# A change to a kernel

A Trainium2 kernel in raw Bass for eight cores. Each change is traced through the code before it is run; then its result is given, and at the end why.

## The reference

~~~python
import jax, jax.numpy as jnp
from jax import lax
import numpy as np
D_MODEL = 1024
BATCH = 8
SEQ = 2048
DEPTH = 2
GRID_W = 64
CTX_LEN = 256
N_HEADS = 8
HEAD_DIM = 64
ATTN_W = N_HEADS * HEAD_DIM
CONV_W = 512
CONV_K = 3
NA_ROWS = 8
NA_COLS = 16
D_FF = 2816
N_EXPERTS = 8
TOP_K = 2
N_DENSE = (DEPTH + 1) // 2
N_MOE = DEPTH // 2
PROJ_W = 3 * ATTN_W + 3 * CONV_W
EPS = 1e-6
NEG_INF = -1e30
kernel_name = "hybrid_natten_shortconv_moe_dit_block"
def rmsnorm(x, g):
    xf = x.astype(jnp.float32)
    y = xf * lax.rsqrt(jnp.mean(xf * xf, axis=-1, keepdims=True) + EPS)
    return y.astype(x.dtype) * g
def modulate(x, g, shift, scale):
    return rmsnorm(x, g) * (1 + scale) + shift
def heads(t):
    return t.reshape(*t.shape[:-1], N_HEADS, HEAD_DIM)
def split_proj(p):
    a, cw = ATTN_W, CONV_W
    q = p[..., :a]
    k = p[..., a:2 * a]
    v = p[..., 2 * a:3 * a]
    bg = p[..., 3 * a:3 * a + cw]
    cg = p[..., 3 * a + cw:3 * a + 2 * cw]
    u = p[..., 3 * a + 2 * cw:]
    return q, k, v, bg, cg, u
def neighbourhood_attention(q, k, v, k_ctx, v_ctx, rpb):
    b, s, h, dh = q.shape
    rows = s // GRID_W
    kh = min(NA_ROWS, rows)
    scale = dh ** -0.5
    q = q.reshape(b, rows, GRID_W, h, dh)
    k = k.reshape(b, rows, GRID_W, h, dh)
    v = v.reshape(b, rows, GRID_W, h, dh)
    r = jnp.arange(rows)
    row_start = jnp.clip(r - kh // 2, 0, rows - kh)
    key_rows = row_start[:, None] + jnp.arange(kh)[None, :]
    k_rows = k[:, key_rows]
    v_rows = v[:, key_rows]
    col = jnp.arange(GRID_W)
    col_start = jnp.clip(col - NA_COLS // 2, 0, GRID_W - NA_COLS)
    in_win = (col[None, :] >= col_start[:, None]) & (col[None, :] < col_start[:, None] + NA_COLS)
    dr = key_rows - r[:, None]
    dc = jnp.clip(col[None, :] - col[:, None], -(NA_COLS - 1), NA_COLS - 1)
    bias = rpb[:, (dr + NA_ROWS - 1)[:, None, :, None], (dc + NA_COLS - 1)[None, :, None, :]]
    s_loc = jnp.einsum('brchd,briwhd->bhrciw', q, k_rows).astype(jnp.float32) * scale + bias[None].astype(jnp.float32)
    s_loc = jnp.where(in_win[:, None, :], s_loc, NEG_INF)
    s_ctx = jnp.einsum('brchd,blhd->bhrcl', q, k_ctx).astype(jnp.float32) * scale
    n_loc = kh * GRID_W
    p = jax.nn.softmax(jnp.concatenate([s_loc.reshape(b, h, rows, GRID_W, n_loc), s_ctx], axis=-1), axis=-1).astype(v.dtype)
    p_loc = p[..., :n_loc].reshape(b, h, rows, GRID_W, kh, GRID_W)
    p_ctx = p[..., n_loc:]
    o = jnp.einsum('bhrciw,briwhd->brchd', p_loc, v_rows) + jnp.einsum('bhrcl,blhd->brchd', p_ctx, v_ctx)
    return o.reshape(b, s, h * dh)
def context_attention(q, k, v):
    b, l, h, dh = q.shape
    s = jnp.einsum('blhd,bmhd->bhlm', q, k).astype(jnp.float32) * (dh ** -0.5)
    p = jax.nn.softmax(s, axis=-1).astype(v.dtype)
    return jnp.einsum('bhlm,bmhd->blhd', p, v).reshape(b, l, h * dh)
def short_conv(u, bg, cg, w_conv):
    s = u.shape[1]
    z = jnp.pad(cg * u, ((0, 0), (CONV_K // 2, CONV_K // 2), (0, 0)))
    y = z[:, 0:s] * w_conv[0]
    for tap in range(1, CONV_K):
        y = y + z[:, tap:tap + s] * w_conv[tap]
    return bg * y
def merge_branches(h, y_attn, y_conv, w_attn_out, w_conv_out, w_gate, b_gate, w_out):
    gates = jax.nn.sigmoid(h @ w_gate + b_gate)
    merged = gates[..., :D_MODEL] * (y_attn @ w_attn_out) + gates[..., D_MODEL:] * (y_conv @ w_conv_out)
    return merged @ w_out
def swiglu(h, wg, wu, wd):
    return (jax.nn.silu(h @ wg) * (h @ wu)) @ wd
def moe_swiglu(h, w_router, w_exp_gate, w_exp_up, w_exp_down):
    logits = (h @ w_router).astype(jnp.float32)
    top_val, top_idx = lax.top_k(logits, TOP_K)
    top_p = jax.nn.softmax(top_val, axis=-1)
    combine = jnp.einsum('...k,...ke->...e', top_p, jax.nn.one_hot(top_idx, N_EXPERTS, dtype=jnp.float32)).astype(h.dtype)
    y = combine[..., 0:1] * swiglu(h, w_exp_gate[0], w_exp_up[0], w_exp_down[0])
    for e in range(1, N_EXPERTS):
        y = y + combine[..., e:e + 1] * swiglu(h, w_exp_gate[e], w_exp_up[e], w_exp_down[e])
    return y
def setup_inputs(seed: int = 0) -> dict:
    key = jax.random.key(seed)
    ks = jax.random.split(key, 26)
    f32 = jnp.float32
    D = D_MODEL
    def nrm(k, shape, scale):
        return jax.random.normal(k, shape, f32) * scale
    return {
        "x": nrm(ks[0], (BATCH, SEQ, D), 1.0),
        "c": nrm(ks[1], (BATCH, D), 1.0),
        "ctx": nrm(ks[2], (BATCH, CTX_LEN, D), 1.0),
        "c_ctx": nrm(ks[3], (D,), 1.0),
        "w_ada": nrm(ks[4], (DEPTH, D, 6 * D), 0.5 * D ** -0.5),
        "b_ada": nrm(ks[5], (DEPTH, 6 * D), 0.02),
        "norm_mix": 1.0 + nrm(ks[6], (DEPTH, D), 0.02),
        "norm_ffn": 1.0 + nrm(ks[7], (DEPTH, D), 0.02),
        "w_in": nrm(ks[8], (DEPTH, D, PROJ_W), D ** -0.5),
        "w_conv": nrm(ks[9], (DEPTH, CONV_K, CONV_W), CONV_K ** -0.5),
        "rpb": nrm(ks[10], (DEPTH, N_HEADS, 2 * NA_ROWS - 1, 2 * NA_COLS - 1), 0.2),
        "w_attn_out": nrm(ks[11], (DEPTH, ATTN_W, D), ATTN_W ** -0.5),
        "w_conv_out": nrm(ks[12], (DEPTH, CONV_W, D), CONV_W ** -0.5),
        "w_gate": nrm(ks[13], (DEPTH, D, 2 * D), D ** -0.5),
        "b_gate": nrm(ks[14], (DEPTH, 2 * D), 0.02),
        "w_out": nrm(ks[15], (DEPTH, D, D), D ** -0.5),
        "w_ffn_gate": nrm(ks[16], (N_DENSE, D, D_FF), D ** -0.5),
        "w_ffn_up": nrm(ks[17], (N_DENSE, D, D_FF), D ** -0.5),
        "w_ffn_down": nrm(ks[18], (N_DENSE, D_FF, D), D_FF ** -0.5),
        "w_router": nrm(ks[19], (N_MOE, D, N_EXPERTS), D ** -0.5),
        "w_exp_gate": nrm(ks[20], (N_MOE, N_EXPERTS, D, D_FF), D ** -0.5),
        "w_exp_up": nrm(ks[21], (N_MOE, N_EXPERTS, D, D_FF), D ** -0.5),
        "w_exp_down": nrm(ks[22], (N_MOE, N_EXPERTS, D_FF, D), D_FF ** -0.5),
        "norm_final": 1.0 + nrm(ks[23], (D,), 0.02),
    }
def reference(x, c, ctx, c_ctx, w_ada, b_ada, norm_mix, norm_ffn, w_in, w_conv, rpb,
              w_attn_out, w_conv_out, w_gate, b_gate, w_out, w_ffn_gate, w_ffn_up, w_ffn_down,
              w_router, w_exp_gate, w_exp_up, w_exp_down, norm_final):
    s_lat = x.shape[1]
    cond_lat = jax.nn.silu(c)
    cond_ctx = jax.nn.silu(c_ctx)
    for l in range(DEPTH):
        last = l == DEPTH - 1
        mod_lat = (cond_lat @ w_ada[l] + b_ada[l])[:, None, :]
        mod_ctx = cond_ctx @ w_ada[l] + b_ada[l]
        sh1, sc1, g1, sh2, sc2, g2 = jnp.split(mod_lat, 6, axis=-1)
        sh1c, sc1c, g1c, sh2c, sc2c, g2c = jnp.split(mod_ctx, 6, axis=-1)
        h = modulate(x, norm_mix[l], sh1, sc1)
        hc = modulate(ctx, norm_mix[l], sh1c, sc1c)
        q, k, v, bg, cg, u = split_proj(h @ w_in[l])
        if last:
            kv_c = hc @ w_in[l][:, ATTN_W:3 * ATTN_W]
            k_c, v_c = kv_c[..., :ATTN_W], kv_c[..., ATTN_W:]
        else:
            q_c, k_c, v_c, bg_c, cg_c, u_c = split_proj(hc @ w_in[l])
        y_attn = neighbourhood_attention(heads(q), heads(k), heads(v), heads(k_c), heads(v_c), rpb[l])
        y_conv = short_conv(u, bg, cg, w_conv[l])
        x = x + g1 * merge_branches(h, y_attn, y_conv, w_attn_out[l], w_conv_out[l], w_gate[l], b_gate[l], w_out[l])
        if not last:
            yc_attn = context_attention(heads(q_c), heads(k_c), heads(v_c))
            yc_conv = short_conv(u_c, bg_c, cg_c, w_conv[l])
            ctx = ctx + g1c * merge_branches(hc, yc_attn, yc_conv, w_attn_out[l], w_conv_out[l], w_gate[l], b_gate[l], w_out[l])
        h = modulate(x, norm_ffn[l], sh2, sc2)
        if not last:
            h = jnp.concatenate([h, modulate(ctx, norm_ffn[l], sh2c, sc2c)], axis=1)
        if l % 2 == 0:
            y = swiglu(h, w_ffn_gate[l // 2], w_ffn_up[l // 2], w_ffn_down[l // 2])
        else:
            y = moe_swiglu(h, w_router[l // 2], w_exp_gate[l // 2], w_exp_up[l // 2], w_exp_down[l // 2])
        x = x + g2 * y[:, :s_lat]
        if not last:
            ctx = ctx + g2c * y[:, s_lat:]
    return rmsnorm(x, norm_final)
~~~

## The kernel

This version passes the check below. Parts that the changes do not touch are left out, as marked.

~~~python
from contextlib import ExitStack
import numpy as np
import concourse.bass as bass
import concourse.mybir as mybir
from concourse.bass_utils import run_bass_kernel_spmd
F32 = mybir.dt.float32
BF16 = mybir.dt.bfloat16
I32 = mybir.dt.int32
AF = mybir.ActivationFunctionType
ALU = mybir.AluOpType
AX = mybir.AxisListType
D = 1024
S_LAT = 2048
L_CTX = 256
T_ALL = S_LAT + L_CTX
DFF = 2816
NE = 8
NV = 304
TILES = [(0, 512), (512, 512), (1024, 512), (1536, 512), (2048, 256)]
NEG = -1e30
NJ = 22
BIG = 1048576.0
GR = [(0, 3), (3, 3), (6, 3), (9, 3), (12, 3), (15, 3), (18, 2), (20, 2)]
WO_GROUPS = [(0, 3), (3, 3), (6, 2)]
HALVES = [[[0, 1], [2, 3, 4]], [[0, 1], [2, 3]]]
TL_ALL = [0, 1, 2, 3, 4]
class Sig:
    def __init__(self, nc, stack, book, name, step=1):
        self.sem = stack.enter_context(nc.semaphore("s_" + name))
        self.n = 0
        self.step = step
        self.old = book.get(name)
        self.new = {}
        book[name] = self.new
    def tick(self, *key):
        self.n += self.step
        self.new[key] = self.n
        return self.step
    def at(self, *key):
        if self.old is None:
            return self.new.get(key, 1)
        return self.old[key]
    def total(self):
        return max(self.old.values()) if self.old else 1
class Eng:
    def __init__(self, e):
        self.e = e
        self.seen = {}
    def wait_ge(self, sig, *key):
        v = sig.at(*key)
        if self.seen.get(sig, 0) < v:
            self.e.wait_ge(sig.sem, v)
            self.seen[sig] = v
    def wait_all(self, sig):
        v = sig.total()
        if self.seen.get(sig, 0) < v:
            self.e.wait_ge(sig.sem, v)
            self.seen[sig] = v
BT = 128
NB = 39
NP = 11
ND = 3
NV3 = 3 * NB
RC = {}
_o = 0
for _n, _w in (("wdesc", 8), ("thr", 128), ("bio", NB), ("sio", NP), ("pio", 1), ("seg", 128), ("iota", 128), ("bth", NB + 1), ("tok", 16), ("dump", 2), ("ust", 128)):
    RC[_n] = (_o, _w)
    _o += _w
NRC = _o
NRCS = NRC - 128
class Arena:
    def __init__(self, nc):
        self.nc = nc
        self.lo = 16512
        self.hi = 229344
    def take(self, name, shape, dt, hi=False):
        size = 4 if dt in (F32, I32) else 2
        for d in shape[1:]:
            size *= d
        size = (size + 31) // 32 * 32
        if hi:
            self.hi -= size
            off = self.hi
        else:
            off = self.lo
            self.lo += size
        if self.lo > self.hi:
            raise ValueError(f"sbuf: {name} {self.lo} {self.hi}")
        return self.nc.alloc_sbuf_tensor_at("s_" + name, shape, dt, offset=off)
class Space:
    pass
def v3(t, a):
    return t.rearrange("p (a b) -> p a b", a=a)
def loc(i, b):
    return NP + i if i < ND and b % 2 else i
def units_of(l):
    u = [(r * 64, min(max(r - 4, 0), 24)) for r in range(32)]
    if l == 0:
        u += [(S_LAT + c * 64, None) for c in range(4)]
    return u
def chunks_of(rsr):
    ch = []
    if rsr is not None:
        if rsr % 2 == 0:
            ch = [(64 + j * 128, 128, rsr // 2 + j) for j in range(4)]
        else:
            ch = [(j * 128, 128, (rsr - 1) // 2 + j) for j in range(4)]
            ch.append((512, 64, (rsr - 1) // 2 + 4))
    return ch + [(576, 128, 16), (704, 128, 17)]
def steps(g, n=1):
    for _ in range(n):
        if g is None or next(g, "END") == "END":
            return
def x_ready(e, K, l, n, k, ti):
    if n == 1:
        e.wait_ge(K.xwo, l, k, ti)
    elif l == 0:
        e.wait_all(K.ldx)
    else:
        e.wait_ge(K.xff, len(GR) - 1, k, ti)
def pe_program(K, pe):
    t = pe.e
    def group(bank, n, lhs, rhs, k=8):
        for i in range(k):
            ins = t.matmul(bank[:, :n], lhsT=lhs(i), rhs=rhs(i), start=(i == 0), stop=(i == k - 1))
        return ins
    def norm(l, n, tiles):
        for ti in tiles:
            N = TILES[ti][1]
# ... lines 130 to 149 left out
    def mod1():
        for m in range(48):
            pe.wait_ge(K.ldada1[m % 8], m)
            slab = v3(K.ada1_t[m % 8][:], 8)
            for k in range(8):
                ins = t.matmul(K.banks[5][:, 2 * m:2 * m + 2], lhsT=slab[:, k, :], rhs=K.condS[:, 2 * k:2 * k + 2], start=(k == 0), stop=(k == 7))
            ins.then_inc(K.mod1.sem, K.mod1.tick(m))
            yield
    def row_bcast(name, b0):
        for h in range(2):
            if h == 0 and name == "abc":
                pe.wait_ge(K.cvb)
            pe.wait_ge(*K.bank_freed[(name, h)])
            for k4 in range(4):
                pe.wait_ge(K.dg, name, h * 4 + k4)
                ins = t.matmul(K.banks[b0 + h][:, k4 * 128:(k4 + 1) * 128], lhsT=K.onesf[:], rhs=K.dg_t[k4 % 2][:], start=True, stop=True)
                ins.then_inc(K.rb.sem, K.rb.tick(name, h * 4 + k4))
# ... lines 167 to 187 left out
    for l in range(2):
# ... lines 189 to 203 left out
        for hp in range(4):
# ... lines 205 to 215 left out
            for ti in TL_ALL:
                N = TILES[ti][1]
# ... lines 218 to 237 left out
            for s in range(-3, nU + 1):
# ... lines 239 to 248 left out
                if 0 <= u < nU:
                    q0, rsr = units[u]
                    S = K.S_t[u % 2]
# ... lines 252 to 284 left out
        for j in range(4):
# ... lines 286 to 288 left out
            for ti in tl_q:
                N = TILES[ti][1]
# ... lines 291 to 368 left out
        for gi, (j0, G) in enumerate(GR):
# ... lines 370 to 374 left out
            for ix in range(6):
                if ix < 5:
                    ti = ix
                    N = TILES[ti][1]
# ... lines 379 to 394 left out
                if ix >= 1:
                    ti = ix - 1
                    N = TILES[ti][1]
# ... lines 398 to 413 left out
    pe.wait_all(K.ldust)
    t.matmul(K.banks[0][:, 0:128], lhsT=K.ust_t[:], rhs=K.Ab, start=True, stop=False)
    t.matmul(K.banks[0][:, 0:128], lhsT=K.onesb[:], rhs=K.Sx, start=False, stop=True).then_inc(K.rk.sem, K.rk.tick())
    for q in range(4):
        pe.wait_ge(K.rmap, q)
        if q == 0:
            pe.wait_ge(K.rt, "slot")
        for c in range(8):
            ins = t.matmul(K.banks[4][:, 0:NV3], lhsT=K.mA[q % 2][:, c * 128:(c + 1) * 128], rhs=K.mR[q % 2][:, c, :], start=(q == 0 and c == 0), stop=(q == 3 and c == 7))
        ins.then_inc(K.mapm.sem, K.mapm.tick(q))
    K.bank_freed[("g2", 0)] = K.bank_freed[("g2", 1)] = (K.rt, "slot")
    row_bcast("g2", 2)
    K.bank_freed[("nf", 0)] = (K.rbev, "g2", 0)
    K.bank_freed[("nf", 1)] = (K.rbev, "g2", 1)
    row_bcast("nf", 2)
    def rows_t(b):
        pe.wait_ge(K.ldh[b % 2], b)
        if b > 0:
            pe.wait_ge(K.hbc, b - 1)
        for k in range(8):
            ins = t.transpose(out=K.ptb[1][:, k * 128:(k + 1) * 128], in_=K.hrow[b % 2][:, k * 128:(k + 1) * 128], identity=K.identb[:])
        ins.then_inc(K.htp.sem, K.htp.tick(b))
    def gate_up(s):
        b, i = divmod(s, NP)
        if i == 0:
            pe.wait_ge(K.hbc, b)
        if s >= 3:
            pe.wait_ge(K.eab, s - 3)
        elif s == 2:
            pe.wait_ge(K.rbev, "g2", 0)
        if b == 0:
            pe.wait_ge(K.ldw1[i])
        else:
            pe.wait_ge(K.ldw[loc(i, b)], b)
        w = v3(K.W[loc(i, b)][:, 0:4096], 8)
        for k in range(8):
            ins = t.matmul(K.banks[s % 3][:, :], lhsT=K.hbT[b % 2][:, k * 128:(k + 1) * 128], rhs=w[:, k, :], start=(k == 0), stop=(k == 7))
        ins.then_inc(K.eg.sem, K.eg.tick(s))
    def act_t(s):
        pe.wait_ge(K.eab, s)
        if s >= 2:
            pe.wait_ge(K.ecp, s - 2)
        for j in range(2):
            ins = t.transpose(out=K.etb[s % 2][:, j * 128:(j + 1) * 128], in_=K.eact[s % 3][:, j * 128:(j + 1) * 128], identity=K.identb[:])
        ins.then_inc(K.etp.sem, K.etp.tick(s))
    def down(s):
        b, i = divmod(s, NP)
        pe.wait_ge(K.ecp, s)
        if i == 0 and b > 0:
            pe.wait_ge(K.eys, b - 1)
        for j in range(2):
            for h in range(2):
                o = 4096 + j * 1024 + h * 512
                ins = t.matmul(K.accs[h][:, :], lhsT=K.eacT[s % 3][:, j * 128:(j + 1) * 128], rhs=K.W[loc(i, b)][:, o:o + 512],
                               start=(i == 0 and j == 0), stop=(i == NP - 1 and j == 1))
        ins.then_inc(K.ed.sem, K.ed.tick(s))
# ... lines 470 to 480 left out
def act_program(K, act):
# ... lines 482 to 536 left out
    def row_bcast(name, dst, b0):
        for h in range(2):
            act.wait_ge(K.rb, name, h * 4 + 3)
            a.activation(out=dst[:, h * 512:(h + 1) * 512], in_=K.banks[b0 + h][:, :], func=AF.Copy).then_inc(K.rbev.sem, K.rbev.tick(name, h))
# ... lines 541 to 544 left out
    for l in range(2):
# ... lines 546 to 604 left out
        for hi, hf in enumerate(HALVES[l]):
# ... lines 606 to 608 left out
            for m in range(8):
                for ti in hf:
                    N = TILES[ti][1]
# ... lines 612 to 631 left out
        for gi, (j0, G) in enumerate(GR):
            for ti in TL_ALL:
                N = TILES[ti][1]
# ... lines 635 to 654 left out
    def rows_copy(b):
        act.wait_ge(K.htp, b)
        if b >= 2:
            act.wait_ge(K.eg, (b - 1) * NP - 1)
        a.activation(out=K.hbT[b % 2][:], in_=K.ptb[1][:, :], func=AF.Copy).then_inc(K.hbc.sem, K.hbc.tick(b))
    act.wait_all(K.ldhx)
    for i in range(2):
        act.wait_all(K.stx[i])
    rows_copy(0)
    for s in range(NB * NP + 1):
# ... lines 665 to 677 left out
        if i == 5 and b + 1 < NB:
            rows_copy(b + 1)
    act.wait_all(K.scat)
    for c in range(1, 16, 2):
        a.dma_start(out=K.xb[c][:], in_=K.xk_d[c * 128:(c + 1) * 128, :]).then_inc(K.ldxb[c].sem, K.ldxb[c].tick(c))
    sst = K.sst
    for c in range(16):
# ... lines 685 to 693 left out
def dve_program(K, dve):
# ... lines 695 to 709 left out
    def mod_finish(l, bank):
        v.tensor_tensor(out=K.modsb[:, l * 96:(l + 1) * 96], in0=bank[:, 0:96], in1=K.vecs[:, 16 + l * 96:16 + (l + 1) * 96], op=ALU.add).then_inc(
            K.modw.sem, K.modw.tick(l))
        dve.wait_ge(K.modw, l)
        for n in range(2):
            no = (208 if n == 0 else 224) + l * 8
            for w in range(2):
                ins = v.scalar_tensor_tensor(out=K.am4[:, l, n, :, w], in0=K.mod4[:, l, 1 + 3 * n, :, w], scalar=1.0, in1=K.vecs[:, no:no + 8], op0=ALU.add, op1=ALU.mult)
                if (n, w) != (1, 1):
                    ins.then_inc(K.modw.sem, K.modw.tick(l, n, w))
                else:
                    ins.then_inc(K.modv.sem, K.modv.tick(l))
    def row_bcast(name, col):
        for k in range(8):
            if k >= 2:
                dve.wait_ge(K.rb, name, k - 2)
            elif name in ("shbc", "nf"):
                dve.wait_ge(K.rb, "abc" if name == "shbc" else "g2", 6 + k)
            v.tensor_scalar(out=K.dg_t[k % 2][:], in0=K.identf[:], scalar1=col(k), scalar2=None, op0=ALU.mult).then_inc(K.dg.sem, K.dg.tick(name, k))
    def tok_norm(cs):
        for c in cs:
# ... lines 731 to 738 left out
            if c > 0:
                dve.wait_ge(K.htk, c - 1)
            v.scalar_tensor_tensor(out=K.tnw[:, :], in0=K.xstg[i][:], scalar=rsc, in1=K.abc[:], op0=ALU.mult, op1=ALU.mult).then_inc(K.tkn.sem, K.tkn.tick(c))
            yield
            dve.wait_ge(K.tkn, c)
# ... lines 744 to 754 left out
    for l in range(2):
# ... lines 756 to 780 left out
        for hp in range(4):
# ... lines 782 to 791 left out
            for s in range(-3, nU + 1):
                u = s + 2
                if 0 <= u < nU:
                    lo = 0 if units[u][1] is not None else 512
                    dve.wait_ge(K.sc, l, hp, u)
                    if u >= 3:
                        dve.wait_ge(K.exd, l, hp, u - 3)
                    v.tensor_reduce(out=K.nmx[u % 3][:], in_=K.S_t[u % 2][:, lo:768], axis=AX.X, op=ALU.max, negate=True).then_inc(K.mx.sem, K.mx.tick(l, hp, u))
                if 0 <= s < nU:
                    n = len(chunks_of(units[s][1]))
                    dve.wait_ge(K.tp, l, hp, s)
                    if s >= 2:
                        dve.wait_ge(K.ov, l, hp, s - 2)
                    v.tensor_copy(out=K.PTs[s % 2][:, 0:n * 128], in_=K.ptb[s % 2][:, 0:n * 128]).then_inc(K.ptc.sem, K.ptc.tick(l, hp, s))
                u = s + 1
                if 0 <= u < nU:
# ... lines 808 to 875 left out
        def residual(gi, ti):
            t0, N = TILES[ti]
            w = 0 if ti < 4 else 1
            for m in range(8):
                dve.wait_ge(K.fd, gi, m, ti)
                if gi > 0:
                    dve.wait_ge(K.xff, gi - 1, m, ti)
                v.scalar_tensor_tensor(out=K.xT[:, m, t0:t0 + N], in0=K.banks[K.bank_of[("fd", gi, m, ti)]][:, :N], scalar=K.modv_t(0, 5, m, w),
                                       in1=K.xT[:, m, t0:t0 + N], op0=ALU.mult, op1=ALU.add).then_inc(K.xff.sem, K.xff.tick(gi, m, ti))
# ... lines 885 to 911 left out
    def done(ins, *key):
        ins.then_inc(K.rt.sem, K.rt.tick(*key))
        dve.wait_ge(K.rt, *key)
    def first_max(src, msk, nm):
        done(v.tensor_reduce(out=ex[0], in_=src, axis=AX.X, op=ALU.max), nm, 0)
        done(v.tensor_tensor(out=tt, in0=src, in1=ex[0].unsqueeze(2).to_broadcast([128, 16, 8]), op=ALU.is_equal), nm, 1)
        done(v.tensor_tensor(out=tt, in0=tt, in1=rcv("wdesc").unsqueeze(1).to_broadcast([128, 16, 8]), op=ALU.mult), nm, 2)
        done(v.tensor_reduce(out=ex[1], in_=tt, axis=AX.X, op=ALU.max), nm, 3)
        done(v.tensor_tensor(out=msk, in0=tt, in1=ex[1].unsqueeze(2).to_broadcast([128, 16, 8]), op=ALU.is_equal), nm, 4)
# ... lines 921 to 964 left out
    done(v.tensor_copy(out=K.gidx[:], in_=mp[:, 0:NB]), "gidx")
    dmp = rcv("dump")
    done(v.tensor_scalar(out=K.mG[:, 0, 0:NB], in0=mp[:, 2 * NB:3 * NB], scalar1=dmp[:, 0:1], scalar2=dmp[:, 1:2], op0=ALU.mult, op1=ALU.add), "dump")
    done(v.tensor_tensor(out=K.sidx[:], in0=K.mG[:, 0, 0:NB], in1=mp[:, 0:NB], op=ALU.add), "sidx")
    done(v.tensor_copy(out=K.sprob[:], in_=mp[:, NB:2 * NB]), "sprob")
# ... lines 970 to 986 left out
    wix = K.widx[:].rearrange("p (b j) -> p b j", b=NB)
    for (bb, j0, j1) in ((b2, 0, ND), (b1, ND, NP)):
        ins = v.scalar_tensor_tensor(out=wix[:, :, j0:j1], in0=bb.unsqueeze(2).to_broadcast([128, NB, j1 - j0]), scalar=rcv("pio"),
                                     in1=rcv("sio")[:, j0:j1].unsqueeze(1).to_broadcast([128, NB, j1 - j0]), op0=ALU.add, op1=ALU.add)
    done(ins, "widx")
    row_bcast("g2", lambda k: K.modv_t(1, 5, k, 0))
    row_bcast("nf", lambda k: K.vcol(240 + k))
    done(v.tensor_copy(out=K.sprob[:], in_=K.sprob[:]), "end")
    for i in range(2):
        dve.wait_all(K.stx[i])
    def evac(b):
        dve.wait_ge(K.ed, b * NP + NP - 1)
        if b == 0:
            dve.wait_ge(K.rbev, "nf", 1)
        if b >= 2:
            dve.wait_ge(K.scat, b - 2)
        for h in range(2):
            ins = v.scalar_tensor_tensor(out=K.yst[b % 2][:, h * 512:(h + 1) * 512], in0=K.accs[h][:, :], scalar=K.sprob[:, b:b + 1], in1=K.abc[:, h * 512:(h + 1) * 512],
                                         op0=ALU.mult, op1=ALU.mult)
        ins.then_inc(K.eys.sem, K.eys.tick(b))
    for s in range(NB * NP):
        b, i = divmod(s, NP)
        dve.wait_ge(K.esl, s)
        if s >= 3:
            dve.wait_ge(K.etp, s - 3)
        v.tensor_tensor(out=K.eact[s % 3][:], in0=K.esil[s % 3][:], in1=K.banks[s % 3][:, 256:512], op=ALU.mult).then_inc(K.eab.sem, K.eab.tick(s))
        if i == 1 and b > 0:
# ... lines 1014 to 1022 left out
def pool_program(K, pool):
    p = pool.e
    p.dma_start(out=K.identb[:], in_=K.ident_d).then_inc(K.ldidb.sem, K.ldidb.tick())
    for cb in range(12):
        if cb >= 3:
            pool.wait_ge(K.mod0, cb - 3)
        p.dma_start(out=K.ada_t[cb % 3][:], in_=K.wada_d[0, cb]).then_inc(K.ldada[cb % 3].sem, K.ldada[cb % 3].tick(cb))
    def ring(l, j):
        sig = K.ldring[l][j % 2]
        if j in (0, 1):
            if l == 0:
                pool.wait_ge(K.modv, 0)
            else:
                pool.wait_all(K.fd)
        elif j <= 5:
            if j - 2 < 4:
                pool.wait_ge(K.proj, l, j - 2, "v", 4)
        elif j < 10:
            pool.wait_ge(K.cp, l, j - 6, "u", TL_ALL[-2] if l else 4)
        else:
            jj = j - 2 - 8
            hi, r = divmod(jj, 11)
            hf = HALVES[l][hi]
            if r < 8:
                pool.wait_ge(K.mg, l, r, hf[-1], 1, "y")
            else:
                m0, cnt = WO_GROUPS[r - 8]
                pool.wait_ge(K.wo, l, m0 + cnt - 1, hf[-1])
        src = j if j < 8 else 8 + (j - 8) % 11
        if src < 16:
            p.dma_start(out=K.ring_t[l][j % 2][:], in_=K.wmix_d[l, src]).then_inc(sig.sem, sig.tick(j))
        else:
            w = 8 * WO_GROUPS[src - 16][1] * 128
            p.dma_start(out=K.ring_t[l][j % 2][:, 0:w], in_=K.wmix_d[l, src][:, 0:w]).then_inc(sig.sem, sig.tick(j))
    def cast(n):
        for i in range(K.ncast, min(K.ncast + n, 2 * NE * NP)):
            p.dma_start(out=K.wb_d[i * 64:(i + 1) * 64, :], in_=K.wexp_d[i * 64:(i + 1) * 64, :]).then_inc(K.cst.sem, K.cst.tick(i))
            K.ncast = i + 1
    def slab1(m):
        if m >= 48:
            return
        sig = K.ldada1[m % 8]
        if m >= 8:
            pool.wait_ge(K.mod1, m - 8)
        else:
            pool.wait_ge(K.modv, 0)
        p.dma_start(out=K.ada1_t[m % 8][:], in_=K.wada1_d[m]).then_inc(sig.sem, sig.tick(m))
    for l in range(2):
        for j in range(2):
            ring(l, j)
        if l == 0:
            for m in range(8):
                slab1(m)
            for hp in range(4):
                ring(0, hp + 2)
                for m in range(12):
                    slab1(12 * hp + 8 + m)
                    cast(1)
        else:
            for j in range(2, 6):
                ring(l, j)
                cast(12)
        for j in range(6, 30):
            ring(l, j)
            cast(1)
        if l == 1:
            break
        pool.wait_ge(K.wo, 0, 7, 4)
        pool.wait_ge(K.xwo, 0, 7, 4)
        for job in range(24):
            gi, i = divmod(job, 3)
            G = GR[gi][1]
            if job >= 6:
                if i < 2:
                    pool.wait_ge(K.fg, GR[gi - 2][0] + GR[gi - 2][1] - 1, 4, "u")
                else:
                    pool.wait_ge(K.fd, gi - 2, 7, 4)
            w = 8 * G * 128 if i < 2 else G * 1024
            sig = K.ldff[job % 6]
            p.dma_start(out=K.ff_t[job % 6][:, 0:w], in_=K.wffn_d[gi, i][:, 0:w]).then_inc(sig.sem, sig.tick(job))
            if job >= 6:
                cast(3)
        p.dma_start(out=K.ust_t[:], in_=K.rc_d[:, NRCS:NRC]).then_inc(K.ldust.sem, K.ldust.tick())
    bnd = p.to_reg(S_LAT + 127)
    bndw = p.to_reg(NE * NP * 128 - 1)
    def rows(b):
        if b >= 2:
            pool.wait_ge(K.htp, b - 2)
        p.indirect_dma_start(out=K.hrow[b % 2][:], out_offset=None, in_=K.hx_d, in_offset=bass.IndirectOffsetOnAxis(ap=K.gidx[:, b:b + 1], axis=0),
                             bounds_check=bnd, oob_is_err=False).then_inc(K.ldh[b % 2].sem, K.ldh[b % 2].tick(b))
    def weights(b, i):
        if i < ND:
            if b >= 2:
                pool.wait_ge(K.ed, (b - 2) * NP + i)
        else:
            pool.wait_ge(K.ed, (b - 1) * NP + i)
        sig, prev = K.ldw[loc(i, b)], b - 2 if i < ND else b - 1
        if prev <= 0:
            pool.wait_ge(K.ldw1[loc(i, b)])
        else:
            pool.wait_ge(sig, prev)
        p.indirect_dma_start(out=K.W[loc(i, b)][:], out_offset=None, in_=K.wb_d, in_offset=bass.IndirectOffsetOnAxis(ap=K.widx[:, b * NP + i:b * NP + i + 1], axis=0),
                             bounds_check=bndw, oob_is_err=False).then_inc(sig.sem, sig.tick(b))
    def scatter(b):
        pool.wait_ge(K.eys, b)
        if b > 0:
            pool.wait_ge(K.scat, b - 1)
        else:
            pool.wait_ge(K.rt, "sidx")
        p.indirect_dma_start(out=K.xk_d, out_offset=bass.IndirectOffsetOnAxis(ap=K.sidx[:, b:b + 1], axis=0), in_=K.yst[b % 2][:], in_offset=None,
                             bounds_check=bnd, oob_is_err=True, compute_op=ALU.add).then_inc(K.scat.sem, K.scat.tick(b))
    pool.wait_ge(K.rt, "gidx")
    pool.wait_all(K.ldhx)
    rows(0)
    rows(1)
    pool.wait_ge(K.rt, "widx")
    for i in range(2):
        pool.wait_all(K.stx[i])
    pool.wait_all(K.stz)
    for b in range(NB):
        if b + 1 < NB:
            for i in range(ND):
                weights(b + 1, i)
        if 1 <= b < NB - 1:
            rows(b + 1)
        if b >= 1:
            scatter(b - 1)
        if b + 1 < NB:
            for i in range(ND, NP):
                weights(b + 1, i)
    scatter(NB - 1)
def first_weights(K, sp, n):
    i = n if n < NP else n - NP
    sp.e.dma_start(out=K.W[n][:], in_=K.wb_d[i * 128:(i + 1) * 128, :]).then_inc(K.ldw1[n].sem, K.ldw1[n].step)
def sp_program(K, sp):
    s = sp.e
    s.dma_start(out=K.vecs[:], in_=K.vecs_d).then_inc(K.ldvec.sem, K.ldvec.tick())
    s.dma_start(out=K.identf[:], in_=K.ident_d).then_inc(K.ldidf.sem, K.ldidf.tick())
    for k in range(8):
        s.dma_start(out=K.xT[:, k, 0:S_LAT], in_=K.xT_d[k * 128:(k + 1) * 128, :]).then_inc(K.ldx.sem, K.ldx.tick(k, 0))
        s.dma_start(out=K.xT[:, k, S_LAT:T_ALL], in_=K.ctxT_d[k * 128:(k + 1) * 128, :]).then_inc(K.ldx.sem, K.ldx.tick(k, 1))
    sp.wait_ge(K.const, 3)
    s.dma_start(out=K.xk_d[S_LAT:S_LAT + 128, :].rearrange("p (a b) -> p a b", a=4), in_=K.zt[:].unsqueeze(1).to_broadcast([128, 4, 256])).then_inc(K.stz.sem, K.stz.tick())
    for l in range(2):
        if l == 1:
            sp.wait_all(K.fd)
            s.dma_start(out=K.wr_t[:], in_=K.wr_d).then_inc(K.ldwr.sem, K.ldwr.tick())
            s.dma_start(out=K.rc_t[:], in_=K.rc_d[:, 0:NRCS]).then_inc(K.ldrc.sem, K.ldrc.tick())
        else:
            sp.wait_ge(K.modv, 0)
        s.dma_start(out=K.maskt[l][:], in_=K.mask_d[:, 0:64]).then_inc(K.ldmask.sem, K.ldmask.tick(l))
        for hp in range(4):
            if hp > 0:
                sp.wait_ge(K.bias, l, hp - 1)
            s.dma_start(out=K.biasf[l][:], in_=K.bias_d[l][:, hp * 960:(hp + 1) * 960]).then_inc(K.ldbias.sem, K.ldbias.tick(l, hp))
    def store_h(c):
        sp.wait_ge(K.htk, c)
        s.dma_start(out=K.hx_d[c * 128:(c + 1) * 128, :], in_=K.htok(c)).then_inc(K.ldhx.sem, K.ldhx.tick(c))
    for c in range(16):
        if c == 8:
            sp.wait_all(K.wo)
            sp.wait_all(K.mr)
            sp.wait_all(K.cst)
            for i in range(5):
                first_weights(K, sp, i)
        sp.wait_ge(K.xs, c, 1)
        s.dma_start(out=K.xk_d[c * 128:(c + 1) * 128, :], in_=K.xstg[c % 2][:]).then_inc(K.stx[c % 2].sem, K.stx[c % 2].tick(c))
        if c > 0:
            store_h(c - 1)
    store_h(15)
    sp.wait_ge(K.xt, 15, 1)
    sp.wait_ge(K.lgm, 15)
    for i in range(5, NP):
        first_weights(K, sp, i)
    sp.wait_ge(K.rt, "end")
    sp.wait_all(K.mapm)
    sp.wait_all(K.ldhx)
    sp.wait_ge(K.ldh[1], 1)
    for i in range(NP, NP + ND):
        first_weights(K, sp, i)
    sp.wait_all(K.scat)
    for c in range(0, 16, 2):
        s.dma_start(out=K.xb[c][:], in_=K.xk_d[c * 128:(c + 1) * 128, :]).then_inc(K.ldxb[c].sem, K.ldxb[c].tick(c))
    for c in range(16):
        sp.wait_ge(K.ob, c)
        s.dma_start(out=K.out_d[c * 128:(c + 1) * 128, :], in_=K.obt[c % 8][:]).then_inc(K.stout[c % 8].sem, K.stout[c % 8].tick(c))
    for i in range(8):
        sp.wait_all(K.stout[i])
def emit(book):
    nc = bass.Bass("TRN2", target_bir_lowering=False)
    K = Space()
    def din(name, shape):
        return nc.dram_tensor(name, shape, F32, kind="ExternalInput").ap()
    K.xT_d = din("xT", [D, S_LAT])
    K.ctxT_d = din("ctxT", [D, L_CTX])
    K.vecs_d = din("vecs", [128, NV])
    K.ident_d = din("ident", [128, 128])
    K.mask_d = din("mask", [128, 15 * 64])
    K.bias_d = din("biasT", [2, 128, 4 * 15 * 64])
    K.wr_d = din("wr", [128, 64])
    K.wada_d = din("wada", [2, 12, 128, 4096])
    K.wada1_d = din("wadaL1", [48, 128, 1024])
    K.wmix_d = din("wmix", [2, 19, 128, 3072])
    K.wffn_d = din("wffn", [8, 3, 128, 3072])
    K.wexp_d = din("wexp", [NE * NP * 128, 6144])
    K.rc_d = din("rc", [128, NRC])
    K.out_d = nc.dram_tensor("out", [S_LAT, D], F32, kind="ExternalOutput").ap()
    K.wb_d = nc.dram_tensor("wexpb", [NE * NP * 128, 6144], BF16).ap()
    K.hx_d = nc.dram_tensor("htok", [S_LAT, D], BF16).ap()
    K.xk_d = nc.dram_tensor("xtok", [S_LAT + 128, D], F32).ap()
    K.ncast = 0
    K.bank_of, K.proj_freed, K.mg_freed, K.bank_freed, K.zhist, K.mr_hist, K.si_hist, K.last_norm = {}, {}, {}, {}, {}, [], [], None
    with ExitStack() as ctx:
        A = Arena(nc)
        K.xT = A.take("xT", [128, 8, T_ALL], F32, hi=True)
        xoff = A.hi
        K.hT = A.take("hT", [128, 8 * T_ALL], BF16, hi=True)
        hoff = A.hi
        def hv(k, ti):
            t0, N = TILES[ti]
            return K.hT[:, t0 * 8 + k * N:t0 * 8 + (k + 1) * N]
        K.hv = hv
        K.vecs = A.take("vecs", [128, NV], F32)
        K.modsb = A.take("modsb", [128, 192], F32)
        K.amod = A.take("amod", [128, 64], F32)
        K.condS = A.take("condS", [128, 16], BF16)
        K.identf = A.take("identf", [128, 128], F32)
        K.identb = A.take("identb", [128, 128], BF16)
        K.onesb = A.take("onesb", [128, 128], BF16)
        K.onesf = A.take("onesf", [128, 128], F32)
        K.epst = A.take("epst", [128, 1], F32)
        sqoff = A.lo
        K.sqw = A.take("sq", [128, 1024], BF16)
        K.sq_t = [K.sqw[:, i * 512:(i + 1) * 512] for i in range(2)]
        sdrs = A.take("sdrs", [128, 1024], F32)
        K.sd_t, K.rs_t = sdrs[:, 0:512], sdrs[:, 512:1024]
        K.t1w = A.take("t1", [128, 1024], F32)
        K.t1 = [K.t1w[:, i * 512:(i + 1) * 512] for i in range(2)]
        K.lg = A.take("lg", [128, 16, 8], F32)
        lo0 = A.lo
        K.ada_t = [A.take(f"wada{i}", [128, 4096], BF16) for i in range(3)]
# ... lines 1264 to 1267 left out
        K.tnw = A.take("tn", [128, 1024], F32)
        K.tn_t = [K.tnw[:, i * 512:(i + 1) * 512] for i in range(2)]
        ztoff = A.lo
        K.zt = A.take("zt", [128, 256], F32)
        K.xstg = [sdrs, xst1]
        K.mod4 = K.modsb[:].rearrange("p (l i k w) -> p l i k w", l=2, i=6, k=8)
        K.am4 = K.amod[:].rearrange("p (l n k w) -> p l n k w", l=2, n=2, k=8)
        def modv_t(l, idx, k, w):
            o = (l * 48 + idx * 8 + k) * 2 + w
            return K.modsb[:, o:o + 1]
        def av(l, n, k, w):
            o = ((l * 2 + n) * 8 + k) * 2 + w
            return K.amod[:, o:o + 1]
        K.modv_t, K.av = modv_t, av
        K.vcol = lambda o: K.vecs[:, o:o + 1]
        psbig = ctx.enter_context(nc.psum_tensor("psbig", [128, 3072], F32))
        K.banks = [psbig[:, i * 512:(i + 1) * 512] for i in range(6)]
        K.ptb = [ctx.enter_context(nc.psum_tensor(f"ptb{i}", [128, 1024], BF16)) for i in range(2)]
        K.pxf = [K.ptb[i][:].bitcast(F32) for i in range(2)]
        K.S_t = [psbig[:, i * 1024:i * 1024 + 768] for i in range(2)]
        K.O_t = [psbig[:, 2048 + i * 128:2048 + (i + 1) * 128] for i in range(2)]
        K.accs = [K.banks[4], K.banks[5]]
        K.ring_t, K.yaT, K.qT, K.kT, K.Vt, K.biasf, K.biasb, K.maskt, K.bgs, K.zz, K.yt, K.ycT, K.mrg = ([None, None] for _ in range(13))
        base = A.lo
        for l in range(2):
# ... lines 1293 to 1308 left out
            T = S_LAT if l else T_ALL
# ... lines 1310 to 1318 left out
            if l == 0:
# ... lines 1320 to 1325 left out
                K.ada1_t = [A.take(f"rwa{i}", [128, 1024], BF16) for i in range(8)]
            if A.lo > A.hi or base_p > A.hi:
                raise ValueError("sbuf")
            A.lo = m0
# ... lines 1330 to 1332 left out
            K.yt[l] = A.take(f"yt{l}", [128, T], F32)
            K.bgs[l] = A.take(f"bgs{l}", [128, T], BF16)
            A.lo = m1
            K.mrg[l] = A.take(f"mrg{l}", [128, 8, 1024 if l else 1280], BF16)
            if l == 0:
                A.lo = base
                K.ff_t = [A.take(f"rf{i}", [128, 3072], BF16) for i in range(6)]
                K.actb = A.take("actb", [128, 3, T_ALL], BF16)
                K.sil_t = [A.take(f"sil{i}", [128, 512], F32) for i in range(2)]
        woff = [base + i * 12288 for i in range(5)] + [xoff + i * 12288 for i in range(6)] + [hoff + i * 12288 for i in range(3)]
        hrowoff = woff[4] + 12288
        if hrowoff + 4096 > A.hi:
            raise ValueError("sbuf: w %d" % A.hi)
        K.W = [nc.alloc_sbuf_tensor_at(f"s_w{j}", [128, 6144], BF16, offset=woff[j]) for j in range(NP + ND)]
        K.hrow = [nc.alloc_sbuf_tensor_at(f"s_hr{i}", [128, 1024], BF16, offset=hrowoff + i * 2048) for i in range(2)]
        def htok(c):
            o = (c // 4) * 4096 + (c % 4) * 1024
            return K.hT[:, o:o + 1024]
        K.htok = htok
        K.dg_t = [K.t1w[:, i * 128:(i + 1) * 128] for i in range(2)]
        K.scr = nc.alloc_sbuf_tensor_at("s_scr", [128, 1024], F32, offset=hoff + 32768)
        e8 = lambda x: x.rearrange("p (c e) -> p c e", e=8)
        K.m1, K.m2, K.tt, K.lg2 = [e8(K.scr[:, i * 128:(i + 1) * 128]) for i in range(4)]
        K.ex = [K.scr[:, 512 + i * 16:512 + (i + 1) * 16] for i in range(8)]
        K.em = [K.scr[:, 640 + i * 8:640 + (i + 1) * 8] for i in range(8)]
        K.cmpt = K.scr[:, 768:768 + 128]
        K.mb = K.scr[:, 896:904]
        K.mA = [nc.alloc_sbuf_tensor_at(f"s_ma{i}", [128, 1024], F32, offset=hoff + i * 4096)[:] for i in range(2)]
        K.mR = [nc.alloc_sbuf_tensor_at(f"s_mr{i}", [128, 8, NV3], F32, offset=hoff + 8192 + i * 3744)[:] for i in range(2)]
        K.mG = nc.alloc_sbuf_tensor_at("s_mg", [128, 8, NB + 1], F32, offset=hoff + 8192 + 7488)[:]
        K.Ab, K.Sx, K.Tb = K.sqw[:, 0:128], K.sqw[:, 128:256], K.sqw[:, 256:264]
        K.yst = [sdrs, K.t1w]
        K.hbT = [nc.alloc_sbuf_tensor_at(f"s_hb{i}", [128, 1024], BF16, offset=tnoff + i * 2048) for i in range(2)]
        K.esil = [nc.alloc_sbuf_tensor_at(f"s_sl{i}", [128, 256], F32, offset=r1off + i * 1024) for i in range(3)]
        K.eact = [nc.alloc_sbuf_tensor_at(f"s_ab{i}", [128, 256], BF16, offset=r1off + 3072 + i * 512 if i < 2 else sqoff) for i in range(3)]
        K.eacT = [nc.alloc_sbuf_tensor_at(f"s_at{i}", [128, 256], BF16, offset=sqoff + 512 + i * 512) for i in range(3)]
        K.etb = [K.ptb[0], K.banks[3].bitcast(BF16)]
        K.xb = [nc.alloc_sbuf_tensor_at(f"s_xb{i}", [128, 1024], F32, offset=xoff + i * 4096) for i in range(16)]
        K.obt = [nc.alloc_sbuf_tensor_at(f"s_ob{i}", [128, 1024], F32, offset=base + i * 4096) for i in range(8)]
        def sig(name, step=1):
            return Sig(nc, ctx, book, name, step)
        K.const, K.cond, K.mod0, K.mod1, K.modw, K.modv = (sig(n) for n in ("const", "cond", "mod0", "mod1", "modw", "modv"))
        K.sq, K.ss, K.sd, K.rs, K.tn, K.h = (sig(n) for n in ("sq", "ss", "sd", "rs", "tn", "h"))
        K.proj, K.qv, K.kk, K.bias, K.sc, K.mx, K.exd, K.ri, K.pn, K.tp, K.ptc, K.ov, K.oev, K.pz = (
            sig(n) for n in ("proj", "qv", "kk", "bias", "sc", "mx", "exd", "ri", "pn", "tp", "ptc", "ov", "oev", "pz"))
        K.cp, K.bc, K.z, K.cvs, K.yc, K.mg, K.sg, K.gm, K.mr, K.wo, K.xwo = (
            sig(n) for n in ("cp", "bc", "z", "cvs", "yc", "mg", "sg", "gm", "mr", "wo", "xwo"))
        K.fg, K.sil, K.ab, K.fd, K.xff = (sig(n) for n in ("fg", "sil", "ab", "fd", "xff"))
        K.wp, K.cvm, K.cvb, K.dg, K.rb, K.rbev, K.xt, K.xs, K.st, K.lgm, K.lgt, K.tkn, K.htk = (
            sig(n) for n in ("wp", "cvm", "cvb", "dg", "rb", "rbev", "xt", "xs", "st", "lgm", "lgt", "tkn", "htk"))
        K.rt, K.rk, K.e4, K.eg, K.esl, K.eab, K.ed, K.eys, K.ob = (
            sig(n) for n in ("rt", "rk", "e4", "eg", "esl", "eab", "ed", "eys", "ob"))
        K.rmap, K.mapm, K.htp, K.hbc, K.etp, K.ecp = (sig(n) for n in ("rmap", "mapm", "htp", "hbc", "etp", "ecp"))
        K.cst, K.ldhx = (sig(n, 16) for n in ("cst", "ldhx"))
        K.ldvec, K.ldidf, K.ldidb, K.ldx, K.stz, K.ldwr, K.ldrc, K.ldust, K.ldmask, K.ldbias, K.scat = (
            sig(n, 16) for n in ("ldvec", "ldidf", "ldidb", "ldx", "stz", "ldwr", "ldrc", "ldust", "ldmask", "ldbias", "scat"))
        K.ldada = [sig(f"ldada{i}", 16) for i in range(3)]
        K.ldada1 = [sig(f"ldadb{i}", 16) for i in range(8)]
        K.ldring = [[sig(f"ldring{l}{i}", 16) for i in range(2)] for l in range(2)]
        K.ldff = [sig(f"ldff{i}", 16) for i in range(6)]
        K.ldw = [sig(f"ldw{j}", 16) for j in range(NP + ND)]
        K.ldw1 = [sig(f"ldwf{j}", 16) for j in range(16)]
        for n in range(NP + ND):
            K.ldw1[n].tick()
        K.ldxb = K.ldw1
        K.ldh = [sig(f"ldh{i}", 16) for i in range(2)]
        K.stx = [sig(f"stx{i}", 16) for i in range(2)]
        K.stout = [sig(f"stout{i}", 16) for i in range(8)]
        K.bank_freed.update({(n, h): (K.cvb,) for n in ("abc", "shbc") for h in range(2)})
        pe_program(K, Eng(nc.tensor))
        act_program(K, Eng(nc.scalar))
        dve_program(K, Eng(nc.vector))
        pool_program(K, Eng(nc.gpsimd))
        sp_program(K, Eng(nc.sync))
    return nc
def build():
    book = {}
    emit(book)
    return emit(book)
def _fm(v):
    v = np.asarray(v, np.float32)
    return np.ascontiguousarray(v.reshape(-1, 128).T)
def _prep_shared(inp):
# ... lines 1416 to 1439 left out
    def put(n, v):
        o, w = RC[n]
        rc[:, o:o + w] = np.broadcast_to(v, (128, w))
    put("ust", np.triu(np.ones((128, 128), np.float32), 1))
    put("wdesc", (8.0 - np.arange(8))[None])
    thr = np.tile(np.arange(16) * float(BT), (8, 1))
# ... lines 1446 to 1450 left out
    put("seg", np.tile((np.arange(16) > 0), 8)[None])
# ... lines 1452 to 1456 left out
    def slab(w, k):
        return w.reshape(k, 128, -1).transpose(1, 0, 2)
# ... lines 1459 to 1475 left out
    def ffn_pack(wg, wu, wd, out):
        Gp, Up, Dp = slab(wg, 8), slab(wu, 8), slab(wd, 22)
        for gi, (j0, G) in enumerate(GR):
            out[gi, 0, :, :8 * G * 128] = Gp[:, :, j0 * 128:(j0 + G) * 128].reshape(128, -1)
            out[gi, 1, :, :8 * G * 128] = Up[:, :, j0 * 128:(j0 + G) * 128].reshape(128, -1)
            out[gi, 2, :, :G * 1024] = Dp[:, j0:j0 + G, :].reshape(128, -1)
# ... lines 1482 to 1510 left out
def make_in_maps(inp):
    sh = _prep_shared(inp)
    x = np.asarray(inp["x"], np.float32)
    cx = np.asarray(inp["ctx"], np.float32)
    maps = []
    for b in range(8):
        d = dict(sh)
        d["xT"] = np.ascontiguousarray(x[b].T)
        d["ctxT"] = np.ascontiguousarray(cx[b].T)
        d["vecs"] = _prep_vecs(inp, b)
        maps.append(d)
    return maps
def kernel(**inputs):
    nc = build()
    maps = make_in_maps(inputs)
    res = run_bass_kernel_spmd(nc, maps, core_ids=list(range(8)))
    out = np.stack([r["out"] for r in res.results], axis=0)
    return out.astype(np.float32)
~~~

## The check

Each version is built for the chip and then run in the instruction-level simulator with its race detector on. The run must end, and the outputs must be finite and agree with the reference within bounds. A version can fail by a data race, a semaphore race, a deadlock, NaN or inf, wrong values, a read of memory that it has not written, or a refusal by the build. The simulator fills memory that was never written with NaN and refuses most reads of bytes that still belong to an earlier tile. The race detector takes semaphore waits and drains, with what follows from them, as order. Queue order serves between TensorE's matmuls and transposes, except in the row-tile case below; on another engine it does not order a compute instruction's write after an earlier compute instruction's read, whatever the distance. It also counts as data races, when nothing orders them, two engines on one PSUM bank and 32-partition quadrant, reads included; two matmuls from different row tiles of one tiling mode into one bank and quadrant; and two Pool instructions in which different Q7 cores both read or both write the same 16 partitions, the cores being counted from each operand's start partition. A wait on an engine's compute instruction covers its earlier compute instructions. Most reads of SBUF or PSUM bytes last written under another tensor's name are refused, padding included.

## Change 1, to the kernel above

~~~diff
--- before.py
+++ after.py
@@ -59,7 +59,9 @@
 BT = 128
 NB = 39
 NP = 11
-ND = 3
+ND = 2
+NHR = 4
+NY = 4
 NV3 = 3 * NB
 RC = {}
 _o = 0
@@ -427,11 +429,11 @@
     K.bank_freed[("nf", 1)] = (K.rbev, "g2", 1)
     row_bcast("nf", 2)
     def rows_t(b):
-        pe.wait_ge(K.ldh[b % 2], b)
+        pe.wait_ge(K.ldh[b % NHR], b)
         if b > 0:
             pe.wait_ge(K.hbc, b - 1)
         for k in range(8):
-            ins = t.transpose(out=K.ptb[1][:, k * 128:(k + 1) * 128], in_=K.hrow[b % 2][:, k * 128:(k + 1) * 128], identity=K.identb[:])
+            ins = t.transpose(out=K.ptb[1][:, k * 128:(k + 1) * 128], in_=K.hrow[b % NHR][:, k * 128:(k + 1) * 128], identity=K.identb[:])
         ins.then_inc(K.htp.sem, K.htp.tick(b))
     def gate_up(s):
         b, i = divmod(s, NP)
@@ -998,10 +1000,10 @@
         dve.wait_ge(K.ed, b * NP + NP - 1)
         if b == 0:
             dve.wait_ge(K.rbev, "nf", 1)
-        if b >= 2:
-            dve.wait_ge(K.scat, b - 2)
+        if b >= NY:
+            dve.wait_ge(K.scat, b - NY)
         for h in range(2):
-            ins = v.scalar_tensor_tensor(out=K.yst[b % 2][:, h * 512:(h + 1) * 512], in0=K.accs[h][:, :], scalar=K.sprob[:, b:b + 1], in1=K.abc[:, h * 512:(h + 1) * 512],
+            ins = v.scalar_tensor_tensor(out=K.yst[b % NY][:, h * 512:(h + 1) * 512], in0=K.accs[h][:, :], scalar=K.sprob[:, b:b + 1], in1=K.abc[:, h * 512:(h + 1) * 512],
                                          op0=ALU.mult, op1=ALU.mult)
         ins.then_inc(K.eys.sem, K.eys.tick(b))
     for s in range(NB * NP):
@@ -1077,14 +1079,16 @@
                 ring(0, hp + 2)
                 for m in range(12):
                     slab1(12 * hp + 8 + m)
-                    cast(1)
+                    if m % 3:
+                        cast(1)
         else:
             for j in range(2, 6):
                 ring(l, j)
-                cast(12)
+                cast(10)
         for j in range(6, 30):
             ring(l, j)
-            cast(1)
+            if l == 1 or j < 27:
+                cast(1)
         if l == 1:
             break
         pool.wait_ge(K.wo, 0, 7, 4)
@@ -1100,16 +1104,16 @@
             w = 8 * G * 128 if i < 2 else G * 1024
             sig = K.ldff[job % 6]
             p.dma_start(out=K.ff_t[job % 6][:, 0:w], in_=K.wffn_d[gi, i][:, 0:w]).then_inc(sig.sem, sig.tick(job))
-            if job >= 6:
-                cast(3)
+            if job >= 8:
+                cast(4 if job < 20 else 2)
         p.dma_start(out=K.ust_t[:], in_=K.rc_d[:, NRCS:NRC]).then_inc(K.ldust.sem, K.ldust.tick())
     bnd = p.to_reg(S_LAT + 127)
     bndw = p.to_reg(NE * NP * 128 - 1)
     def rows(b):
-        if b >= 2:
-            pool.wait_ge(K.htp, b - 2)
-        p.indirect_dma_start(out=K.hrow[b % 2][:], out_offset=None, in_=K.hx_d, in_offset=bass.IndirectOffsetOnAxis(ap=K.gidx[:, b:b + 1], axis=0),
-                             bounds_check=bnd, oob_is_err=False).then_inc(K.ldh[b % 2].sem, K.ldh[b % 2].tick(b))
+        if b >= NHR:
+            pool.wait_ge(K.htp, b - NHR)
+        p.indirect_dma_start(out=K.hrow[b % NHR][:], out_offset=None, in_=K.hx_d, in_offset=bass.IndirectOffsetOnAxis(ap=K.gidx[:, b:b + 1], axis=0),
+                             bounds_check=bnd, oob_is_err=False).then_inc(K.ldh[b % NHR].sem, K.ldh[b % NHR].tick(b))
     def weights(b, i):
         if i < ND:
             if b >= 2:
@@ -1129,22 +1133,22 @@
             pool.wait_ge(K.scat, b - 1)
         else:
             pool.wait_ge(K.rt, "sidx")
-        p.indirect_dma_start(out=K.xk_d, out_offset=bass.IndirectOffsetOnAxis(ap=K.sidx[:, b:b + 1], axis=0), in_=K.yst[b % 2][:], in_offset=None,
+        p.indirect_dma_start(out=K.xk_d, out_offset=bass.IndirectOffsetOnAxis(ap=K.sidx[:, b:b + 1], axis=0), in_=K.yst[b % NY][:], in_offset=None,
                              bounds_check=bnd, oob_is_err=True, compute_op=ALU.add).then_inc(K.scat.sem, K.scat.tick(b))
     pool.wait_ge(K.rt, "gidx")
     pool.wait_all(K.ldhx)
-    rows(0)
-    rows(1)
+    for b in range(NHR - 1):
+        rows(b)
     pool.wait_ge(K.rt, "widx")
     for i in range(2):
         pool.wait_all(K.stx[i])
     pool.wait_all(K.stz)
     for b in range(NB):
+        if b + NHR - 1 < NB:
+            rows(b + NHR - 1)
         if b + 1 < NB:
             for i in range(ND):
                 weights(b + 1, i)
-        if 1 <= b < NB - 1:
-            rows(b + 1)
         if b >= 1:
             scatter(b - 1)
         if b + 1 < NB:
@@ -1197,7 +1201,8 @@
     sp.wait_ge(K.rt, "end")
     sp.wait_all(K.mapm)
     sp.wait_all(K.ldhx)
-    sp.wait_ge(K.ldh[1], 1)
+    for i in range(NHR - 1):
+        sp.wait_ge(K.ldh[i], i)
     for i in range(NP, NP + ND):
         first_weights(K, sp, i)
     sp.wait_all(K.scat)
@@ -1339,12 +1344,13 @@
                 K.ff_t = [A.take(f"rf{i}", [128, 3072], BF16) for i in range(6)]
                 K.actb = A.take("actb", [128, 3, T_ALL], BF16)
                 K.sil_t = [A.take(f"sil{i}", [128, 512], F32) for i in range(2)]
-        woff = [base + i * 12288 for i in range(5)] + [xoff + i * 12288 for i in range(6)] + [hoff + i * 12288 for i in range(3)]
+        woff = [base + i * 12288 for i in range(5)] + [xoff + i * 12288 for i in range(6)] + [hoff + i * 12288 for i in range(ND)]
+        x0 = hoff + ND * 12288
         hrowoff = woff[4] + 12288
         if hrowoff + 4096 > A.hi:
             raise ValueError("sbuf: w %d" % A.hi)
         K.W = [nc.alloc_sbuf_tensor_at(f"s_w{j}", [128, 6144], BF16, offset=woff[j]) for j in range(NP + ND)]
-        K.hrow = [nc.alloc_sbuf_tensor_at(f"s_hr{i}", [128, 1024], BF16, offset=hrowoff + i * 2048) for i in range(2)]
+        K.hrow = [nc.alloc_sbuf_tensor_at(f"s_hr{i}", [128, 1024], BF16, offset=(hrowoff + i * 2048 if i < 2 else x0 + (i - 2) * 2048)) for i in range(NHR)]
         def htok(c):
             o = (c // 4) * 4096 + (c % 4) * 1024
             return K.hT[:, o:o + 1024]
@@ -1361,7 +1367,7 @@
         K.mR = [nc.alloc_sbuf_tensor_at(f"s_mr{i}", [128, 8, NV3], F32, offset=hoff + 8192 + i * 3744)[:] for i in range(2)]
         K.mG = nc.alloc_sbuf_tensor_at("s_mg", [128, 8, NB + 1], F32, offset=hoff + 8192 + 7488)[:]
         K.Ab, K.Sx, K.Tb = K.sqw[:, 0:128], K.sqw[:, 128:256], K.sqw[:, 256:264]
-        K.yst = [sdrs, K.t1w]
+        K.yst = [sdrs, K.t1w] + [nc.alloc_sbuf_tensor_at(f"s_ys{i}", [128, 1024], F32, offset=hoff + 28672 + i * 4096) for i in range(2)]
         K.hbT = [nc.alloc_sbuf_tensor_at(f"s_hb{i}", [128, 1024], BF16, offset=tnoff + i * 2048) for i in range(2)]
         K.esil = [nc.alloc_sbuf_tensor_at(f"s_sl{i}", [128, 256], F32, offset=r1off + i * 1024) for i in range(3)]
         K.eact = [nc.alloc_sbuf_tensor_at(f"s_ab{i}", [128, 256], BF16, offset=r1off + 3072 + i * 512 if i < 2 else sqoff) for i in range(3)]
@@ -1395,7 +1401,7 @@
         for n in range(NP + ND):
             K.ldw1[n].tick()
         K.ldxb = K.ldw1
-        K.ldh = [sig(f"ldh{i}", 16) for i in range(2)]
+        K.ldh = [sig(f"ldh{i}", 16) for i in range(NHR)]
         K.stx = [sig(f"stx{i}", 16) for i in range(2)]
         K.stout = [sig(f"stout{i}", 16) for i in range(8)]
         K.bank_freed.update({(n, h): (K.cvb,) for n in ("abc", "shbc") for h in range(2)})
~~~

### Trace

1. The hunks in the diff's order.
   - Constants: `ND` 3 to 2, `NHR = 4`, `NY = 4`.
   - PE `rows_t`: `K.ldh` and `K.hrow` indexed modulo 4.
   - DVE `evac`: `K.yst` modulo 4, the wait on `K.scat` moves from b-2 to b-4.
   - Pool: `cast(1)` only when `m % 3`; `cast(12)` to `cast(10)`; `cast(1)` only for `l == 1 or j < 27`; the feed-forward jobs cast 4 or 2 from job 8.
   - Pool `rows` and `scatter`: the new moduli; rows 0 to 2 are issued up front and `rows(b + NHR - 1)` opens each loop trip.
   - SP: waits on `K.ldh[0..2]` in place of `K.ldh[1]`.
   - Layout: `woff` ends with `ND` slots; `hrow[2..3]` at `x0`; `yst[2..3]` at `hoff + 28672`; four `ldh` semaphores.

2. Layout in bytes. `xT` takes 8·2304·4 = 73728, so `xoff` = 229344 − 73728 = 155616. `hT` takes 36864, so `hoff` = 118752. W[11] and W[12] fill hoff+0 to +24576. `hrow[2]` is +24576 to +26624, `hrow[3]` is +26624 to +28672, `yst[2]` is +28672 to +32768, and `yst[3]` is +32768 to +36864. The last byte is exactly where `hT` ends and `xT` begins, with no overlap among the new tensors.

3. Does `rows(2)` overwrite live bytes of `hT`? `htok(12)` and `htok(13)` lie at +24576 to +28672 and are read by `store_h`. Pool runs `pool.wait_all(K.ldhx)` before any row gather, so these stores have landed. `mA`, `mR` and `mG` end at +8192+7488+1280 = +16960, and `scr` starts at +32768. No printed view lies under `hrow[2..3]`.

4. Can `evac(3)` overwrite `scr` too early? `yst[3]` lies on it. Most router steps run through `done`, which waits for the result, and the last is keyed `"end"`; the loop comes after it on DVE. The wait covers the earlier reads. `yst[2]` lies on `htok(14..15)`: `evac(2)` waits for `K.ed` of block 2, and PE reached it through `K.ldh`, which Pool issued after `ldhx`. Both are ordered.

5. Row gathers. Trip 0 issues `rows(3)` with no wait; trip 1 issues `rows(4)` into slot 0 after `htp` 0; trip 35 issues `rows(38)` into slot 2 after `htp` 34. PE has read the slot each time. `ldh[0]` goes to 16 with block 0 and to 32 with block 4. SP's wait for 16 comes before it issues W[11]; Pool's `weights(1, 0)` waits on `ldw1[11]`, before `rows(4)`. So no later increment meets SP's wait, and each slot's semaphore has one load in flight.

6. Weight slots. For i = 2, `loc(2, b)` is now 2 for every b. `weights(1, 2)` waits for `ed` 2 and `ldw1[2]`; `weights(2, 2)` waits for `ed` 13 and `ldw[2]` at block 1. `widx` takes its column from `b1`, since `j0` is `ND`. Odd blocks use W[11] and W[12] for i = 0 and 1. `ldw1[13]` now gets its first tick as `ldxb[13]`, in the same way as 14 and 15. The lines that form `b1` and `b2` are left out, but both already serve other columns.

7. Scatter. `evac(4)` reuses `yst[0]` after `scat` 0, `evac(38)` reuses `yst[2]` after `scat` 34. Scatters remain serial through `pool.wait_ge(K.scat, b - 1)`. No cycle appears: trip b needs `htp` b-1, then products of blocks b-1 and b, all of which have their inputs issued earlier.

8. Casts: do they still cover `wb_d`? `cast` moves 64 rows per call unit and the whole is 2·NE·NP = 176 units, 176·64 = 11264 = 8·11·128 rows. Before the change, layer 0 gave 48 + 24 + 18·3 = 126, layer 1 gave 4·12 = 48, making 174, then up to 24 more; the `min` stopped it at 176.
   After the change:
   - `m` in 0..11 with `m % 3` nonzero gives 8 per `hp`, so 32.
   - Layer 0, `j` from 6 to 26: 21, so 53.
   - Jobs 8 to 19: 12·4 = 48, so 101. Jobs 20 to 23: 4·2 = 8, so 109.
   - Layer 1, `j` from 2 to 5: 4·10 = 40, so 149.
   - Layer 1, `j` from 6 to 29: 24, so 173.

   The cap in `cast` never engages. Units 173, 174 and 175 are missing.

9. Is there another writer of those rows? `pool_program` is printed whole and the other printed references to `wb_d` only read. `emit` makes a new `Space` with `K.ncast = 0`, so the first pass leaves nothing over. `sp.wait_all(K.cst)` takes its total from the same count, 173·16 = 2768, so it is met and does not hang. Rows 11072 to 11263 of the internal DRAM tensor `wexpb` therefore stay unwritten.

10. Are they read? `widx` addresses a 128-row slab per expert and i, with bound NE·NP·128 − 1 = 11263, which admits these rows. With 88 slabs, the missing units are half of slab 86 and all of slab 87: in expert order, expert 7 at i = 9 and i = 10. With 4096 routed slots over eight experts and random router weights, expert 7 has tokens in practice. When its first block comes, `weights(b, 9)` and `weights(b, 10)` gather rows that no instruction wrote. The packing in `_prep_shared` is left out, but any packing gives these rows to some expert. The gather index stays in bounds, so it is not skipped for that reason.

11. Weighing. The new buffers, the four-deep rows and the four-deep results are ordered by `ldhx`, `htp`, `scat` and `"end"`. The cast schedule is three units short, a fault of arithmetic that holds on every schedule. The first thing met is the expert weight gather reading DRAM never written. A read of unwritten memory is the forecast, with NaN as the other face of the same fault.

Verdict before the run: it reads memory that it has not written, or goes out of bounds (chance of passing: 3 in 100).

### Result

The version produced NaN or inf.

~~~text
NonfiniteError: wexpb has 393216 nan elements, 50% of the runs that the gather moves
~~~

## Trying a fix

Steps 8 to 10 found it. The 393216 NaN elements are 64 rows of 6144 in `wexpb`, 50% of a 128-row gather: cast unit 173, half of slab 86. The patch must supply the three missing units; `cast(11)` adds four, and the cap in `cast` drops the surplus.

~~~diff
--- before.py
+++ after.py
@@ -1085,5 +1085,5 @@
             for j in range(2, 6):
                 ring(l, j)
-                cast(10)
+                cast(11)
         for j in range(6, 30):
             ring(l, j)
~~~

Layer 0 keeps 109 units; layer 1 requests 44 and 24, or 177, and `min` stops at 176. All 11264 rows are then written, and SP's `wait_all(K.cst)` expects 2816 before the first weight load. No buffer or semaphore is added. The remaining risk is a race the NaN hid, chiefly around the four row buffers, the result buffer over `scr`, or left-out lines; the printed waits appear to order them. Chance of passing: 90 in 100.

The patched version passed the check.

The pass confirms that the missing casts were the fault and that no second fault lay behind the NaN; the patched version was not run on a chip. The patch cures it: every row of `wb_d` now has a writer. It gives up part of the thinning, with layer 1's middle loop back from 10 to 11 against the original 12. `cast(4 if job < 20 else 2)` or the `j < 27` condition could supply the units instead.

## Why change 1 failed

The deciding rule comes from the code: `weights` may gather the last slabs of `wb_d`, so the `cast` calls must total at least `2 * NE * NP` = 176. Before the change the calls asked for 198 and `min` stopped them, so the surplus protected the last slabs. That NaN marks unwritten memory is the checker's rule; by the code a chip would multiply by whatever that DRAM held (not run).

The trace in hindsight. The forecast of a failure, and its fault, were right; the verdict named a read of unwritten memory or out of bounds, while the run reported NaN, which step 11 gave as the other face of that fault. Step 8 decided it, and its totals recount. Step 9 explains why nothing hung.

Step 3 is false in "No printed view lies under `hrow[2..3]`": `htok(12)` and `htok(13)`, which the step itself names, cover +24576 to +28672, and so do `hv(0, 3)` to `hv(3, 3)`. The outcome does not rest on it.

Step 10 leaned on random routing and on the left-out packing; the message settles that a gather met missing rows. The failure alone did not test the ordering claims of steps 3 to 7 to the end; the patched version keeps those lines and passed with the race detector on.

To carry over. When a change redistributes the calls that copy a tensor piece by piece, total them over every loop and branch against the number of pieces. A cap such as `min` hides a surplus, and a wait whose total comes from the issued calls hides a shortfall.
